# A change to a kernel

A Trainium2 kernel in Tile. Each change is traced through the code before it is run; then its result is given, and at the end why.

## The inputs

From the reference program:

~~~python
D_MODEL = 1024
BATCH = 1
SEQ = 512
DEPTH = 2
MEM_LEN = 256
EPS = 1e-6
NEG_INF = -1e30
FORCE_SCORE = 1e4
CONV_CH = 512
CONV_WIDTH = 31
NSA_HEADS = 8
NSA_KV_GROUPS = 2
NSA_HEAD_DIM = 64
CMP_BLOCK = 32
CMP_STRIDE = 16
CMP_HIDDEN = 256
SLC_BLOCK = 64
N_SELECT = 16
WINDOW = 512
NSA_QBLOCK = 64
MLA_HEADS = 4
Q_RANK = 384
KV_RANK = 256
QK_NOPE = 128
QK_ROPE = 64
V_DIM = 128
ROPE_THETA = 10000.0
ATTN_QBLOCK = 128
REL_BUCKETS = 32
REL_MAX_DIST = 128
XATTN_HEADS = 4
XATTN_HEAD_DIM = 128
FFN_HIDDEN = -(-8 * D_MODEL // (3 * 256)) * 256
IN_SIZES = (2 * CONV_CH, NSA_HEADS * NSA_HEAD_DIM, 6 * NSA_KV_GROUPS * NSA_HEAD_DIM, 3 * NSA_HEADS, Q_RANK, KV_RANK, QK_ROPE, 3 * D_MODEL)
IN_COLS = 2 * CONV_CH + NSA_HEADS * NSA_HEAD_DIM + 6 * NSA_KV_GROUPS * NSA_HEAD_DIM + 3 * NSA_HEADS + Q_RANK + KV_RANK + QK_ROPE + 3 * D_MODEL
kernel_name = 'hybrid_conformer_nsa_mla_block'
~~~

The reference program's inputs, by name, type and shape:

~~~text
x: float32 [1, 512, 1024]
mem: float32 [1, 256, 1024]
positions: int32 [1, 512]
rel_bias: float32 [32, 8]
norm_mix: float32 [2, 1024]
norm_xattn: float32 [2, 1024]
norm_mem: float32 [2, 1024]
norm_ffn: float32 [2, 1024]
norm_final: float32 [1024]
w_in: float32 [2, 1024, 6104]
conv_w: float32 [2, 31, 512]
conv_b: float32 [2, 512]
conv_ln_g: float32 [2, 512]
conv_ln_b: float32 [2, 512]
w_branch_conv: float32 [2, 512, 1024]
cmp_pos_k: float32 [2, 32, 64]
cmp_w1_k: float32 [2, 2048, 256]
cmp_b1_k: float32 [2, 256]
cmp_w2_k: float32 [2, 256, 64]
cmp_pos_v: float32 [2, 32, 64]
cmp_w1_v: float32 [2, 2048, 256]
cmp_b1_v: float32 [2, 256]
cmp_w2_v: float32 [2, 256, 64]
w_branch_nsa: float32 [2, 512, 1024]
mla_norm_q: float32 [2, 384]
mla_norm_kv: float32 [2, 256]
w_uq: float32 [2, 384, 768]
w_ukv: float32 [2, 256, 1024]
w_branch_mla: float32 [2, 512, 1024]
w_out: float32 [2, 1024, 1024]
w_xq: float32 [2, 1024, 512]
w_xkv: float32 [2, 1024, 1024]
w_xo: float32 [2, 512, 1024]
w_gate_up: float32 [2, 1024, 5632]
w_down: float32 [2, 2816, 1024]
~~~

## The kernel

This version passes the check below. Parts that the changes do not touch are left out, as marked.

~~~python
import math
from contextlib import ExitStack, nullcontext
from functools import partial
from itertools import chain, cycle, islice, product as pairs
import concourse.bass as bass
import concourse.tile as tile
from concourse import mybir
from concourse._compat import with_exitstack
F32 = mybir.dt.float32
F32R = mybir.dt.float32r
I32 = mybir.dt.int32
AF = mybir.ActivationFunctionType
OP = mybir.AluOpType
PSUM = bass.MemoryType.PSUM
DRAM = bass.MemoryType.DRAM
L = 2
T = 512
D = 1024
NT = T // 128
KD = D // 128
# ... lines 21 to 24 left out
TAPS = 31
HEADS = 8
NCMP = 31
FFN = 2816
# ... lines 29 to 35 left out
    for _ in range(n - 1):
# ... lines 37 to 43 left out
def kernel_body(ctx, tc, x, mem, positions, rel_bias, norm_mix, norm_xattn, norm_mem, norm_ffn, norm_final,
# ... lines 45 to 50 left out
    low = ctx.enter_context(tc.tile_pool(name="low", bufs=1))
# ... lines 52 to 55 left out
    dr = ctx.enter_context(tc.tile_pool(name="dr", bufs=1, space=DRAM))
# ... lines 57 to 60 left out
    def new(tag, shape=(128, 512), dt=F32, name=None):
        return (odd if tag in ODD else sb).tile(list(shape), dt, name=name or tag, tag=tag, bufs=BUFS[tag])
# ... lines 63 to 71 left out
    def hilo(hi, lo, src, scale=None):
        if scale is None:
            nc.scalar.copy(hi, src)
            nc.vector.tensor_tensor(lo, src, f(hi), op=OP.subtract)
        else:
            nc.scalar.activation(hi, src, AF.Copy, scale=scale)
            nc.vector.scalar_tensor_tensor(lo, src, scale, f(hi), op0=OP.mult, op1=OP.subtract)
# ... lines 79 to 93 left out
    def fm_blocks(w, cols, kt):
        per = 2048 // (kt * 128)
        for i in range(0, len(cols), per):
            c = cols[i:i + per]
            n = len(c)
            def parts(raw):
# ... lines 100 to 112 left out
    def fm_steps(o, wu, xs, kt, cols=((0, 512),)):
# ... lines 114 to 120 left out
        for _ in steps:
# ... lines 122 to 140 left out
    xd = dr.tile([T, D], F32, name="xd")
# ... lines 142 to 187 left out
                latest["normed"] = nc.vector.scalar_tensor_tensor(hn[i], xh, r, g[:, i * 512:(i + 1) * 512],
                                                                  op0=OP.mult, op1=OP.mult)
# ... lines 190 to 207 left out
    def turn_next(turns):
        for turned in turns.pop(0) if turns else ():
            turned(latest["product"])
    def first_tokens(x, g, raws):
# ... lines 212 to 222 left out
        def normed(t, c):
            keep(nc.vector.scalar_tensor_tensor(hn[t][c], x(t)[c], factors[t], g[:, c * 512:(c + 1) * 512],
                                                op0=OP.mult, op1=OP.mult))
        def kept_split(hi, lo, src):
            keep(nc.scalar.copy(hi, src))
            keep(nc.vector.tensor_tensor(lo, src, f(hi), op=OP.subtract))
        def turned(t, c):
            k, s = slice(4 * c, 4 * c + 4), slice(t * 128, (t + 1) * 128)
            kept_split(hTh[:, k, s], hTl[:, k, s], turn(hn[t][c], 4).rearrange("p (k c) -> p k c", k=4))
        def weights(i):
            h, lo = (new(w, (128, 1024), F32R)[:, 0:688].rearrange("p (k c) -> p k c", k=2) for w in ("wh", "wl"))
            kept_split(h, lo, raws[i // 2][:, i % 2 * 2:i % 2 * 2 + 2, :])
            return [(2 * i + j, h[:, j, :], lo[:, j, :]) for j in range(2)]
        factor(0)
        normed(0, 0)
        normed(0, 1)
# ... lines 239 to 241 left out
        normed(1, 0)
        yield weights(1)
        normed(1, 1)
# ... lines 245 to 247 left out
        normed(2, 0)
        normed(2, 1)
# ... lines 250 to 252 left out
        normed(3, 0)
        normed(3, 1)
# ... lines 255 to 265 left out
    def rotary_tables():
# ... lines 267 to 271 left out
        k = new("P", name="turns")[:, 0:128].rearrange("p (t d) -> p t d", t=NT)
# ... lines 273 to 275 left out
        for e in (17, 6, 0):
            period = 2.0 * math.pi * 2.0 ** e
            nc.vector.tensor_scalar(k, a, 1.0 / period, magic, op0=OP.mult, op1=OP.add)
            nc.vector.tensor_scalar(k, k, magic, None, op0=OP.subtract)
# ... lines 280 to 290 left out
    def bias_rows():
# ... lines 292 to 294 left out
        for c0, c1 in ((0, 512), (512, NBIAS)):
            oh = new("ca", name="oh")
# ... lines 297 to 299 left out
            s = new("ca", name="vs")
            nc.vector.tensor_copy(s[0:HEADS, 0:c1 - c0], v[0:HEADS, 0:c1 - c0])
            nc.scalar.dma_start(vd[:, c0:c1], s[0:HEADS, 0:c1 - c0])
    def back(ap, first, step, n):
        return bass.AP(tensor=ap.tensor, offset=ap.offset + first, ap=[list(x) for x in ap.ap[:-1]] + [[-step, n]])
    def tm_gemm(accs, units, ks, kt, ahead, turns):
        held = []
        def run(group, t):
            for k, wh, wl in group:
                xh, xl = ks(k)
                xh, xl = xh[:, t * 128:(t + 1) * 128], xl[:, t * 128:(t + 1) * 128]
                o = accs[t][:, 0:wh.shape[-1]]
# ... lines 312 to 314 left out
        for i, group in enumerate(units):
            held.append(group)
            if i == ahead - 1:
                for t in range(NT):
                    for g in held:
                        run(g, t)
                    turn_next(turns)
# ... lines 322 to 326 left out
    def stack_q(dst, src, odd, scale):
        a, b = (slice(64, 128), slice(0, 64)) if odd else (slice(0, 64), slice(64, 128))
        nc.scalar.activation(dst[a], src[a], AF.Copy, scale=scale)
        nc.vector.scalar_tensor_tensor(dst[b], src[a], scale, f(dst[a]), op0=OP.mult, op1=OP.subtract)
    def stack_k(da, db, src, second):
        r = slice(64, 128) if second else slice(0, 64)
        o = slice(0, 64) if second else slice(64, 128)
        nc.scalar.copy(da[r], src[r])
        nc.scalar.copy(da[o], src[r])
# ... lines 336 to 345 stand in the diff
                    yield s[dst], src, None
# ... lines 347 to 362 stand in the diff
        latest["product"] = product
        paced["due"] += paced["rate"]
        if paced["due"] >= 1.0:
            paced["due"] -= 1.0
            for dst, src, op in islice(paced["steps"], 1):
                paced["issued"] += 1
                d = nc.gpsimd.dma_start(dst, src, accum_op=op) if op else nc.gpsimd.dma_start(dst, src)
                tc.add_manual_dep(d.ins, product.ins.name, mybir.DependencyInfo(
                    mybir.DependencyClass.Sync, mybir.DependencyReason.DATA), reason="paced")
    def mix(l, x_src, g_mix, x_now, more_x, spill_x, turns):
        W = w_in[l]
        def tm_load(k0, n=4, between=lambda: None):
            def parts(raw):
                rv = raw[:, :4 * 344].rearrange("p (k c) -> p k c", k=4)
                for k in range(0, 4, n):
                    for j, c0, c1 in ((0, Z_VS, Z_KW), (128, Z_VW, Z_CQ), (280, Z_KR, Z_M)):
                        yield (rv[:, k:k + n, j:j + c1 - c0],
                               W[(k0 + k) * 128:(k0 + k + n) * 128, c0:c1].rearrange("(k p) c -> p k c", p=128))
                    if k == 0:
                        between()
            return load(parts)[:, :4 * 344].rearrange("p (k c) -> p k c", k=4)
        paced["rate"] = 0.17
        if l == 0:
            tm_raw = [tm_load(0, 2, lambda: more_x((1,)))]
            more_x((2, 3))
            tm_raw.append(tm_load(4))
        else:
# ... lines 390 to 392 left out
            for k0 in range(0, KD, 2):
                rv = next(places)[:, :2 * 344].rearrange("p (k c) -> p k c", k=2)
                for j, c0, c1 in ((0, Z_VS, Z_KW), (128, Z_VW, Z_CQ), (280, Z_KR, Z_M)):
                    nc.sync.dma_start(rv[:, :, j:j + c1 - c0],
                                      W[k0 * 128:(k0 + 2) * 128, c0:c1].rearrange("(k p) c -> p k c", p=128))
                tm_raw.append(rv)
# ... lines 399 to 408 left out
        def x_units():
            n = KD // len(tm_raw)
            for i, rv in enumerate(tm_raw):
                for k in range(0, n, 2):
                    if l == 0 and i * n + k < 6:
                        continue
                    h, lo = unit(rv[:, k:k + 2, :], (2, 344))
                    yield [(i * n + k + j, h[:, j, :], lo[:, j, :]) for j in range(2)]
        units = x_units()
        first = list(first_tokens(x_now, g_mix, tm_raw)) if l == 0 else []
# ... lines 419 to 434 left out
        V = [new("op", (128, 4, 128), F32R, name="V") for t in range(NT)]
# ... lines 436 to 448 left out
        for t in tm_gemm(accs, chain(first, units), hx, KD, 3 if l else 2, turns):
# ... lines 450 to 452 left out
            hilo(V[t][:, :, 0:64], V[t][:, :, 64:128], a[:, 0:256].rearrange("p (n c) -> p n c", n=4))
            nc.scalar.copy(kraw[:, t * 64:(t + 1) * 64], a[:, 280:344])
        us = [None] * 4
        def conv_steps(m):
            for i, wu in enumerate(fm_blocks(W, [Z_A + m * 128, Z_B + m * 128], KD)):
                p = bank("mm")
                yield from fm_steps(p, wu, hx, KD)
# ... lines 460 to 463 left out
            th = new("ca", name="th")
            nc.scalar.activation(th, p, AF.Tanh, scale=0.5)
            nc.vector.scalar_tensor_tensor(u[:, TAPS - 1:], th, 1.0, pa, op0=OP.add, op1=OP.mult)
            c = us[m] = new("ca", name="ca")
            tc.cur_priority += 100000
# ... lines 469 to 642 left out
        def scales():
# ... lines 644 to 653 left out
            for c0 in (0, 128):
                w = new("wh", (128, 1024), F32R), new("wl", (128, 1024), F32R)
                for k in range(2):
                    hilo(w[0][:, k * 512:(k + 1) * 512].rearrange("p (h c) -> p h c", h=4),
                         w[1][:, k * 512:(k + 1) * 512].rearrange("p (h c) -> p h c", h=4), rv[:, k, :, c0:c0 + 128])
                wk.append(w)
            yield rk
        def keys(h):
            p = bank(next(idle))
            for k in range(2):
                c = slice(k * 512 + h * 128, k * 512 + (h + 1) * 128)
# ... lines 665 to 668 left out
            hilo(kn[h][0], kn[h][1], kf)
        def values():
            for t in range(NT):
                p = bank(next(idle))
                s = slice(t * 128, (t + 1) * 128)
                for k in range(2):
                    c = slice(k * 512, (k + 1) * 512)
                    mm3(p, ckvT[k][0][:, s], ckvT[k][1][:, s], wk[1][0][:, c], wk[1][1][:, c], k == 0, k == 1)
                Vm[t] = (new("op", dt=F32R), new("op", dt=F32R))
                hilo(Vm[t][0], Vm[t][1], p, rst[:, 4 + t:5 + t])
# ... lines 679 to 683 left out
        def head_scores(h):
            P = [None] * NT
            for i in range(NT - 1, -1, -1):
                n = (i + 1) * 128
                q = slice(i * 128, (i + 1) * 128)
# ... lines 689 to 706 left out
        def head_mix(h, P):
            for j in range(NT - 1, -1, -1):
# ... lines 709 to 711 left out
                r = slice(j * 128, 512)
                ph, pl = new("PTh", dt=F32R), new("PTl", dt=F32R)
                hilo(ph[:, r], pl[:, r], tp[:, r])
                if j == NT - 1:
                    nc.gpsimd.memset(f(ph[:, 0:j * 128]), 0.0)
                def products(j=j, r=r, ph=ph, pl=pl):
                    c = slice(h * 128, (h + 1) * 128)
# ... lines 719 to 726 left out
                    if j == 0:
                        o_mla.append((new("op", dt=F32R, name="om"), new("op", dt=F32R, name="om")))
                        hilo(o_mla[h][0], o_mla[h][1], pvs[h])
# ... lines 730 to 732 left out
        def conv_stats(t):
# ... lines 734 to 743 left out
            nc.vector.tensor_scalar(c, tp, mv[:, 0:1], mv[:, 3:4], op0=OP.subtract, op1=OP.mult)
            cn.append(c)
# ... lines 746 to 748 left out
        def conv_swish(m):
# ... lines 750 to 752 left out
            y = new("ca", name="cy")
            th = new("u", (128, T + TAPS - 1), name="cth")
            nc.scalar.activation(y, tp, AF.Identity, bias=lb[:, m:m + 1], scale=lg[:, m:m + 1])
            nc.scalar.activation(th[:, 0:T], tp, AF.Tanh, bias=hb[:, 4 + m:5 + m], scale=hb[:, m:m + 1])
            nc.vector.scalar_tensor_tensor(y, th[:, 0:T], 1.0, y, op0=OP.add, op1=OP.mult)
            cS.append((new("op", dt=F32R), new("op", dt=F32R)))
            hilo(cS[m][0], cS[m][1], y, 0.5)
        def split4(src):
            r = []
            for k in range(4):
                r.append((new("op", dt=F32R), new("op", dt=F32R)))
                hilo(r[k][0], r[k][1], src[k])
# ... lines 765 to 770 stand in the diff
                p = bank("mm")
                yield from fm_steps(p, next(blocks), hx, KD)
                gt = new("gm")
                nc.scalar.activation(gt, p, AF.Tanh, scale=0.5)
                ahead.append(gt)
            ahead = []
            yield from gate()
            for m in range(KD):
                if m + 1 < KD:
                    yield from gate()
# ... lines 781 to 789 left out
                for k in range(4):
                    yield
                    mm3(y, wh[:, k, e:e + 128], wl[:, k, e:e + 128], act[k][0], act[k][1], k == 0, k == 3)
                gt = ahead.pop(0)
                if b == 2:
                    acc.append(new("op", name="acc"))
# ... lines 796 to 805 stand in the diff
        def begin(g, i):
            if g not in tables:
                tables[g] = []
                for r in range(2):
                    tab = new("gB" if g == 1 and r == 0 else "BT", (128, 2, 512))
                    nc.sync.dma_start(tab, bass.AP(tensor=vd.tensor, offset=vd.offset + (4 * g + 2 * r) * NBIAS,
                                                   ap=[[1, 128], [NBIAS, 2], [1, 512]]))
                    tables[g].append(tab)
            return g24[:, i, g * 12:(g + 1) * 12].rearrange("p (h b) -> p h b", b=3), tables[g]
        def compressed_scores(g, i):
            until(f"group {g}")
            gates, BT = begin(g, i)
            q = slice(i * 128, (i + 1) * 128)
# ... lines 819 to 827 left out
            for r in range(2):
                h2 = slice(2 * r, 2 * r + 2)
                nc.vector.tensor_tensor(Av[:, h2, 0:nb], Sv[:, h2, 0, 0:nb], back(BT[r], 96 + 128 * i, 16, nb), op=OP.add)
# ... lines 831 to 833 left out
            nc.vector.tensor_tensor(Av[:, :, 0:nb], Av[:, :, 0:nb],
                                    m4[:, 0:4, None].to_broadcast([128, 4, nb]), op=OP.subtract)
# ... lines 836 to 844 left out
        def branch_scores(g, i, b, hs):
            gates, BT = begin(g, i)
            q = slice(i * 128, (i + 1) * 128)
# ... lines 848 to 853 left out
            P = []
            for h0 in range(0, m, per):
                group = range(h0, min(h0 + per, m))
                S = bank("s")
                p = new("P")
                for k in group:
                    c = slice((k - h0) * n, (k - h0 + 1) * n)
                    nc.tensor.matmul(S[:, c], Q2[4 * g + hs[k]][:, q], ka[:, 0:n], start=True, stop=False)
                    nc.tensor.matmul(S[:, c], Q2[4 * g + hs[k]][:, q], kb[:, 0:n], start=False, stop=True)
                for k in group:
                    h = hs[k]
                    c = slice((k - h0) * n, (k - h0 + 1) * n)
                    nc.vector.tensor_tensor_reduce(out=p[:, c], in0=S[:, c], in1=back(BT[h // 2][:, h % 2, :], n - 1, 1, n),
# ... lines 867 to 870 left out
                    P.append(p[:, c])
# ... lines 872 to 878 left out
        def compressed_mix(g, i, P):
# ... lines 880 to 882 left out
            pc = new("PTh", dt=F32R)
            nc.gpsimd.memset(f(pc[64:128]), 0.0)
            hilo(pc[0:32], pc[32:64], tp[0:32])
# ... lines 886 to 891 left out
        def branch_mix(g, i, b, hs, P):
            m = len(hs)
            per = 4 // m
            for j0 in range(0, i + 1, per):
# ... lines 896 to 902 left out
                ph, pl = new("PTh", dt=F32R), new("PTl", dt=F32R)
                hilo(ph[:, 0:w], pl[:, 0:w], tp[:, 0:w])
                def products(js=js, ph=ph, pl=pl):
                    o = pvs[g, i][:, hs[0] * 128:(hs[0] + m) * 128]
                    last = b == 1 and js[-1] == i and hs[-1] == 3
                    for j in js:
                        c = slice((j - js[0]) * m * 128, (j - js[0] + 1) * m * 128)
                        nc.tensor.matmul(o, V[j][:, 2 * b + g, :], ph[:, c], start=False, stop=False)
                        nc.tensor.matmul(o, V[j][:, 2 * b + g, :], pl[:, c], start=False, stop=last and j == i)
                    if last:
# ... lines 913 to 978 left out
        for t in range(NT):
            p = bank(next(idle))
            s = slice(t * 128, (t + 1) * 128)
# ... lines 982 to 987 left out
            qrot.append(qr)
# ... lines 989 to 1005 left out
        for g in range(2):
            for i in range(NT - 1, -1, -1):
                units.append((compressed_scores, compressed_mix, (g, i)))
# ... lines 1009 to 1013 left out
        def start(n):
            nonlocal started
            while started < min(n, len(units)):
                P = None
                scores, _, args = units[started]
                for P in scores(*args):
                    yield
                ready.append(P)
                started += 1
        paced["rate"] = 0.17
        for _ in start(1):
# ... lines 1025 to 1027 left out
        for u, (_, mix, args) in enumerate(units):
            scores = start(u + 2 if u < 3 else u + 3)
            for now in mix(*args, ready[u]):
# ... lines 1031 to 1034 left out
            for _ in scores:
# ... lines 1036 to 1039 left out
        paced["rate"] = 0.17
        run(merge_steps(1, w_branch_nsa[l], split4([o_nsa[0][:, k, :] for k in range(4)])))
        return fin, vT[:, 173:181]
    def raw_halves():
        return cycle([v[:, i] for v in [new("raw", (128, 2, 1024)) for _ in range(2)] for i in range(2)])
    def row_units(w, kt):
        places = raw_halves()
        for k in range(kt):
            v = next(places)
            nc.sync.dma_start(v, w[k * 128:(k + 1) * 128, :])
            h, lo = unit(v, (1024,))
            yield k, h, lo
    def residual(acts, kt, w, xs, after, tail=2, then={}):
        tags = ("t", "t", "s", "s", "mm", "mm", "mm", "pv")
        accs = [bank(tag) for tag in tags]
        held = []
        def tokens(a, t):
            if len(a.shape) == 3:
                return a[:, t // 2, t % 2 * 128:(t % 2 + 1) * 128]
            return a[:, t * 128:(t + 1) * 128]
        def run(group, t):
            for c in range(2):
                for k, wh, wl in group:
                    xh, xl = (tokens(a, t) for a in acts(k))
                    o = accs[2 * t + c]
                    r = slice(c * 512, (c + 1) * 512)
                    nc.tensor.matmul(o, xh, wh[:, r], start=k == 0, stop=False)
                    nc.tensor.matmul(o, xh, wl[:, r], start=False, stop=False)
                    tick(nc.tensor.matmul(o, xl, wh[:, r], start=False, stop=k == kt - 1))
        for u in row_units(w, kt):
            then.get(u[0], lambda: None)()
            held.append(u)
            if len(held) > tail:
                g = [held.pop(0)]
                for t in range(NT):
                    run(g, t)
        for t in range(NT):
            run(held, t)
            for c in range(2):
                nc.vector.tensor_tensor(xs[t][c], xs[t][c], accs[2 * t + c], op=OP.add)
            after(t)
    def load_x(src, xs, tiles=range(NT), queues=(nc.sync, nc.sync)):
        for t in tiles:
            hs = []
            for c in range(2):
                h = new("op", name="x")
                latest["x"] = queues[c].dma_start(h, src[t * 128:(t + 1) * 128, c * 512:(c + 1) * 512])
# ... lines 1087 to 1109 stand in the diff
            nc.vector.tensor_tensor(o, a, b, op=op)
        def later(o, a, op=OP.add):
            tc.cur_priority += 100000
            add(o, o, a, op)
            tc.cur_priority -= 100000
        def done(i, t, p):
            x, y = xs[t], xs[2 + t]
# ... lines 1117 to 1125 left out
            elif i == 3:
                add(U[t], U[t], p)
                later(x[1], U[t], OP.subtract)
                later(y[1], U[t], OP.subtract)
            elif i == 4:
                add(x[1], x[1], p, OP.subtract)
                after(t)
            elif i == 5:
                add(y[0], y[0], p)
                add(y[1], y[1], p, OP.subtract)
                before(2 + t)
# ... lines 1137 to 1143 stand in the diff
            accs = [bank(tag) for tag in tags[i]]
            then = []
            def run(n, u, t):
                for k in range(u[0].shape[1]):
                    j = 2 * n + k
                    xh, xl = (v[:, k, t * 128:(t + 1) * 128] for v in side[n])
                    nc.tensor.matmul(accs[t], xh, u[0][:, k, :], start=j == 0, stop=False)
                    nc.tensor.matmul(accs[t], xh, u[1][:, k, :], start=False, stop=False)
                    tick(nc.tensor.matmul(accs[t], xl, u[0][:, k, :], start=False, stop=j == nj - 1))
            held = []
            for n in range(N):
                j = 2 * n
                m = min(2, nj - j)
                v = next(places).rearrange("p (k c) -> p k c", k=2)[:, 0:m]
                nc.sync.dma_start(v, w[:, j:j + m, :])
                held.append((n, unit(v, (m, 512))))
                then.append(ahead(n))
                if n + hold < N:
                    for t in range(2):
                        run(*held[0], t)
                    held = []
                elif i < 6 or n == N - 1:
# ... lines 1166 to 1171 stand in the diff
            if i == 0:
                more_x()
            for t in range(2):
                done(i, t, accs[t])
            if i == 0:
                side = e21
            else:
                side = then
    def spill(xs):
        for t in range(NT):
            for c in range(2):
                nc.gpsimd.dma_start(xd[t * 128:(t + 1) * 128, c * 512:(c + 1) * 512], xs[t][c])
    xin = x[0]
    x_src = xin
    xs = load_x(xin, [], (0,), (nc.sync, nc.scalar))
    with tc.issue_after(latest["x"].ins):
        g_mix = load_gain(norm_mix[0])
# ... lines 1189 to 1195 stand in the diff
        xs = load_x(x_src, [])
        mT = [(new("op", dt=F32R), new("op", dt=F32R)) for _ in range(4)]
        if l == 0:
            hn = []
            for t in range(2):
                hs = []
                for c in range(2):
                    h = new("P", name="mr")
                    nc.sync.dma_start(h, mem[0, t * 128:(t + 1) * 128, c * 512:(c + 1) * 512])
                    hs.append(h)
                hn.append(norm_rows(hs, None))
        for i in range(4):
            if l == 0:
# ... lines 1209 to 1213 left out
                h = new("ca", name="mt")
# ... lines 1215 to 1218 left out
                nc.sync.dma_start(m, md[i])
            for k in range(2):
                c = slice(k * 256, (k + 1) * 256)
                hilo(mT[i][0][:, c], mT[i][1][:, c], m[:, c], g_mem[:, 2 * i + k:2 * i + k + 1])
        def mx(k):
            return [w[:, (k % 2) * 256:(k % 2 + 1) * 256] for w in mT[k // 2]]
# ... lines 1225 to 1233 stand in the diff
            p = bank("mm")
            for k in range(KD):
                a, b = mx(k)
                mm3(p[:, 0:256], wu[0][:, k, :], wu[1][:, k, :], a, b, k == 0, k == KD - 1)
            c = slice((h % 2) * 256, (h % 2 + 1) * 256)
            hilo(kx[h // 2][0][:, c], kx[h // 2][1][:, c], p[:, 0:256])
            turn_next(turns)
        qx = []
        blocks = fm_blocks(w_xq[l], [128 * h for h in range(4)], KD)
        def queries():
            p = bank("mm")
            fm_gemm(p, next(blocks), hx, KD)
            qx.append((new("op", dt=F32R, name="qx"), new("op", dt=F32R, name="qx")))
            hilo(qx[-1][0], qx[-1][1], p)
        sc = 128 ** -0.5
        def probabilities(m):
            P = []
            for i in range(NT):
                q = slice(i * 128, (i + 1) * 128)
                S = bank("s")
                for o in range(2):
                    c = slice(o * 256, (o + 1) * 256)
# ... lines 1256 to 1262 left out
                for o in range(2):
                    c = slice(o * 256, (o + 1) * 256)
# ... lines 1265 to 1267 left out
                for o in range(2):
                    c = slice(o * 256, (o + 1) * 256)
                    nc.vector.tensor_scalar(p[:, c], p[:, c], s[:, 6 + o:7 + o], None, op0=OP.mult)
                P.append(p)
            return P
        ox = []
        def mixed(m, P):
            for o in range(2):
                h = 2 * m + o
                pv = bank("pv")
                for t in range(2):
# ... lines 1279 to 1282 left out
                    ph, pl = new("ca", dt=F32R, name="phx"), new("ca", dt=F32R, name="plx")
                    hilo(ph, pl, tp)
                    hc = slice(h * 128, (h + 1) * 128)
                    mm3(pv, vx[t][0][:, hc], vx[t][1][:, hc], ph, pl, t == 0, t == 1)
                ox.append((new("op", dt=F32R, name="ox"), new("op", dt=F32R, name="ox")))
                hilo(ox[h][0], ox[h][1], pv)
# ... lines 1289 to 1294 left out
        vx = [(new("op", dt=F32R, name="vx"), new("op", dt=F32R, name="vx")) for _ in range(2)]
        pm = [bank("mm"), bank("mm")]
        for k0 in range(0, KD, 4):
# ... lines 1298 to 1300 left out
            for k1 in range(0, 4, 2):
                wh, wl = unit(rv[:, k1:k1 + 2, :], (2, 512))
                for k2 in range(2):
                    k = k0 + k1 + k2
                    a, b = mx(k)
                    for t in range(2):
                        s = slice(t * 128, (t + 1) * 128)
                        mm3(pm[t], a[:, s], b[:, s], wh[:, k2, :], wl[:, k2, :], k == 0, k == KD - 1)
        for t in range(2):
            hilo(vx[t][0], vx[t][1], pm[t])
        mixed(0, P0)
        P1 = probabilities(1)
        mixed(1, P1)
        hlow = new("o8", (128, 4, 512), name="hlow")
        hhigh = [new("BT", (128, 2, 512), name="hhigh") for _ in range(2)]
        keep = [[(hlow, 0)], [(hhigh[0], 0), (hhigh[1], 2)]]
        residual(lambda k: ox[k], 4, w_xo[l], xs, lambda t: norm_to_hT(xs[t], g_f, t, keep))
        for t in range(NT):
            for c in range(2):
# ... lines 1320 to 1327 stand in the diff
        quarter = iter([h[:, k:k + 2, 256:512] for h in (hTh, hTl) for k in (0, 2)])
        shared = {"o8": [], "BT": []}
        def home(tags, dt):
            tag = next(tags)
            if tag == "h":
                return next(quarter)
            if tag in shared:
                if not shared[tag]:
                    n = 4 if tag == "o8" else 2
# ... lines 1337 to 1342 left out
        kept = []
        def act_slot(m):
            if m % 4 == 0:
                kinds = [(plain, F32)] * 2 + [(halved, F32R)] * 2
                if m + 4 <= FFN // 128:
                    group = [[home(*kind) for kind in kinds] for _ in range(2)]
                else:
                    group = [[t[:, i:i + 1, :] for t in (home(*kind) for kind in kinds[::2]) for i in range(2)]
                             for _ in range(2)]
                kept.append(group)
            return [v[:, m % 4 // 2, :] for v in kept[-1][m % 2]]
        def keep_act(m, a, b, sign=1.0):
            d = act_slot(m)
            for i in range(2):
                q = slice(i * 256, (i + 1) * 256)
# ... lines 1358 to 1370 stand in the diff
            k2 = slice(2 * kk, 2 * kk + 2)
            r11, r12 = hlow[:, k2, q0], hlow[:, k2, q1]
            r21, r22 = hhigh[kk][:, :, q0], hhigh[kk][:, :, q1]
            t = [new("P", (128, 2, 256), name="t") for _ in range(4)]
            tc.cur_priority += 100000
            nc.vector.tensor_tensor(t[0], r11, r12, op=OP.subtract)
            nc.vector.tensor_tensor(t[2], r22, r12, op=OP.subtract)
            nc.vector.scalar_tensor_tensor(t[1], t[0], -1.0, r22, op0=OP.mult, op1=OP.subtract)
            nc.vector.scalar_tensor_tensor(t[3], t[1], -1.0, r21, op0=OP.mult, op1=OP.subtract)
            for i in range(4):
                h, lo = new("op", (128, 2, 256), F32R, name="rh"), new("op", (128, 2, 256), F32R, name="rl")
                hilo(h, lo, t[i])
                for k in range(2):
                    rT[i][2 * kk + k] = h[:, k, :], lo[:, k, :]
            tc.cur_priority -= 100000
        token_sums(0)
        cols = [0, 128, FFN, FFN + 128]
        pg = {}
        for i, wu in enumerate(fm_blocks(w_gate_up[l], cols, KD)):
            m = i % 2
            p = bank("mm")
            fm_gemm(p, wu, hx, KD, ((0, 256), (256, 512)))
# ... lines 1393 to 1403 left out
        def product(o, w, j, xs4):
            c = slice(j * 128, (j + 1) * 128)
# ... lines 1406 to 1415 left out
        side = lambda i: lambda k: rT[i][k]
        W = w_gate_up[l]
# ... lines 1418 to 1422 left out
        def split(v):
            return unit(v, (4, 256))
        for m in range(2, FFN // 128, 2):
            c = m * 128
            p1 = [bank("mm") for _ in range(2)]
            p26 = [bank("t") for _ in range(2)]
            p75 = [bank("s") for _ in range(2)]
            p43 = [bank("mm"), bank("pv")]
            ka, kb, g = ([new("P", name="k") for _ in range(2)] for _ in range(3))
            gate0 = fetch(W, c, 0)
            u = split(gate0)
# ... lines 1434 to 1436 left out
            s01 = fetch(sums[0], c - 256, 0)
            u = split(s01)
            for j in range(2):
                product(p75[j][:, q1], u, j, side(0))
            gate1 = fetch(W, c, 4)
            u = split(gate1)
# ... lines 1443 to 1445 left out
            u = split(s01)
            nc.vector.tensor_tensor(gate1, gate1, s01, op=OP.add)
            for j in range(2):
                product(p26[j][:, q1], u, j, side(1))
                nc.vector.tensor_tensor(halves(ka[j]), halves(p26[j]), twice(g[j][:, q0]), op=OP.add)
            u = split(gate1)
            for j in range(2):
                product(p43[j][:, q1], u, j, x22)
            u = split(fetch(sums[2], c - 256, 0))
            for j in range(2):
                product(p75[j][:, q0], u, j, side(2))
                nc.vector.tensor_tensor(halves(kb[j]), halves(p75[j]), twice(ka[j][:, q1]), op=OP.add)
                nc.vector.tensor_tensor(ka[j][:, q1], p75[j][:, q1], kb[j][:, q0], op=OP.add)
                nc.scalar.activation(ka[j][:, q0], ka[j][:, q0], AF.Silu)
            u = split(fetch(W, FFN + c, 4))
            for j in range(2):
                product(p43[j][:, q0], u, j, side(3))
                nc.vector.tensor_tensor(g[j], p43[j], kb[j], op=OP.add)
                nc.scalar.activation(g[j][:, q1], g[j][:, q1], AF.Silu)
# ... lines 1465 to 1471 stand in the diff
            def after(t):
                turns.append(norm_then_turn(xs[t], g_next, t, begun=begun.get(t)))
        else:
            def before(t):
                begun[t] = second_squared(xs[t])
                scaled[t] = new("ca", name="xg")
                if t == 2:
                    nc.vector.tensor_tensor(scaled[t], xs[t][1], g_next[:, 512:1024], op=OP.mult)
                else:
                    nc.vector.scalar_tensor_tensor(scaled[t], xs[t][1], -0.5, g_next[:, 512:1024], op0=OP.mult, op1=OP.mult)
                    nc.scalar.activation(warm[:, 0:1], begun[t][0][:, 1:2], AF.Sqrt)
            def after(t):
                rows = slice(t * 128, (t + 1) * 128)
                if t < 2:
                    for c, h in enumerate(norm_rows(xs[t], g_next)):
# ... lines 1487 to 1489 left out
                square(ss, xs[t], hn, 0)
                r = rstd_of(ss, 2) if t == 2 else rstd_refined(ss)
                nc.vector.scalar_tensor_tensor(hn[0], xs[t][0], r, g_next[:, 0:512], op0=OP.mult, op1=OP.mult)
                if t == 2:
                    nc.vector.tensor_scalar(g_next[:, 0:512], g_next[:, 0:512], -0.5, None, op0=OP.mult)
                nc.sync.dma_start(out[0, rows, 0:512], hn[0])
# ... lines 1496 to 1502 stand in the diff
        g_mix = g_next
_INS = ['x', 'mem', 'positions', 'rel_bias', 'norm_mix', 'norm_xattn', 'norm_mem', 'norm_ffn', 'norm_final',
        'w_in', 'conv_w', 'conv_b', 'conv_ln_g', 'conv_ln_b', 'w_branch_conv',
        'cmp_pos_k', 'cmp_w1_k', 'cmp_b1_k', 'cmp_w2_k', 'cmp_pos_v', 'cmp_w1_v', 'cmp_b1_v', 'cmp_w2_v',
        'w_branch_nsa', 'mla_norm_q', 'mla_norm_kv', 'w_uq', 'w_ukv', 'w_branch_mla', 'w_out',
        'w_xq', 'w_xkv', 'w_xo', 'w_gate_up', 'w_down']
_OUTS = [((1, T, D), 'float32')]
# ... lines 1510 to 1527 left out
def kernel(**inputs):
# ... lines 1529 to 1531 left out
    from concourse import mybir as _mybir
    from concourse.bass_utils import run_bass_kernel_spmd as _run
    nc = _bacc.Bacc("TRN2", target_bir_lowering=False, num_devices=1)
    arrays, args = {}, []
    given = {name: inputs[name] for name in _INS} | {f"c_{k}": v for k, v in constants().items()}
    for name, a in given.items():
        a = _np.ascontiguousarray(a)
        arrays[f"in_{name}_dram"] = a
        args.append(nc.dram_tensor(f"in_{name}_dram", a.shape, _mybir.dt.from_np(a.dtype), kind="ExternalInput").ap())
    for i, (shape, dtype) in enumerate(_OUTS):
        dt = _mybir.dt.from_np(_np.dtype(dtype))
        args.append(nc.dram_tensor(f"out_{i}_dram", shape, dt, kind="ExternalOutput").ap())
# ... lines 1544 to 1547 left out
~~~

## The check

Each version is built for the chip and then run in the instruction-level simulator with its race detector on. The run must end, and the outputs must be finite and agree with the reference within bounds. A version can fail by a data race, a semaphore race, a deadlock, NaN or inf, wrong values, a read of memory that it has not written, or a refusal by the build. The simulator fills memory that was never written with NaN and refuses most reads of bytes that still belong to an earlier tile. Tile gives a tile its slot at its first write; tiles of one tag take their slots in the order in which the code first writes them, while other ready work may be reordered; a deadlock over slots is found when the kernel is built.

## Change 1, to the kernel above

~~~diff
--- before.py
+++ after.py
@@ -336,10 +336,11 @@
         nc.vector.tensor_tensor(db[r], src[r], f(da[r]), op=OP.subtract)
         nc.scalar.copy(db[o], db[r])
     def summed(l):
-        W, V = w_gate_up[l], w_down[l]
+        W, V, O = w_gate_up[l], w_down[l], w_out[l]
         n, rows = FFN - 256, 64
         up = {i: dr.tile([512, n], F32, name=f"up{l}_{i}") for i in (0, 2)}
         down = {i: dr.tile([128, FFN // 256, 512], F32, name=f"down{l}_{i}") for i in range(4)}
+        mixed = {i: dr.tile([128, D // 256, 512], F32, name=f"mixed{l}_{i}") for i in range(4)}
         def added(s, w):
             for dst, src in ((0, w[1][0]), (2, w[0][0]), (1, w[0][0]), (3, w[0][1])):
                 if dst in s:
@@ -347,16 +348,27 @@
             for dst, src in ((0, w[1][1]), (2, w[1][0]), (1, s[0]), (3, s.get(1))):
                 if dst in s:
                     yield s[dst], src, OP.add
+        def rows_of(V, sums):
+            for j in range(V.shape[0] // 256):
+                yield from added({i: t[:, j, :] for i, t in sums.items()},
+                                 [[V[(2 * j + e) * 128:(2 * j + e + 1) * 128, o:o + 512] for e in range(2)]
+                                  for o in (0, 512)])
         def steps():
+            yield from rows_of(O, mixed)
             for r, c in pairs(range(0, 512, rows), (0, n // 2)):
                 yield from added({i: t[r:r + rows, c:c + n // 2] for i, t in up.items()},
                                  [[W[q + r:q + r + rows, o + 256 + c:o + 256 + c + n // 2] for q in (0, 512)]
                                   for o in (0, FFN)])
-            for j in range(FFN // 256):
-                yield from added({i: t[:, j, :] for i, t in down.items()},
-                                 [[V[(2 * j + e) * 128:(2 * j + e + 1) * 128, o:o + 512] for e in range(2)]
-                                  for o in (0, 512)])
-        return up, down, steps()
+            yield from rows_of(V, down)
+        return up, down, mixed, steps()
+    def combine(group):
+        (b11, b12), (b21, b22) = (h[0:2] for h in group)
+        tc.cur_priority += 100000
+        nc.vector.tensor_tensor(b11, b11, b12, op=OP.subtract)
+        nc.vector.tensor_tensor(b21, b22, b21, op=OP.subtract)
+        nc.vector.tensor_tensor(b21, b21, b11, op=OP.add)
+        nc.vector.tensor_tensor(b12, b22, b12, op=OP.subtract)
+        tc.cur_priority -= 100000
     latest = {}
     paced = {"due": 0.0, "rate": 0.0, "issued": 0, "steps": iter(())}
     def tick(product):
@@ -765,6 +777,16 @@
             return r
         acc = []
         fin = []
+        def keep_mix(m, y):
+            if m % 4 == 0:
+                fin.append([[new("op", (128, 2, 256), dt, name="mix") for dt in (F32, F32, F32R, F32R)] for _ in range(2)])
+            d = [v[:, m % 4 // 2, :] for v in fin[-1][m % 2]]
+            for i in range(2):
+                q = slice(i * 256, (i + 1) * 256)
+                nc.vector.tensor_tensor(d[i], acc[m][:, q], y[:, q], op=OP.add)
+            hilo(d[2], d[3], d[0], 0.5)
+            if m % 4 == 3:
+                combine(fin[-1])
         def merge_steps(b, w, act):
             blocks = fm_blocks(W, [Z_M + b * D + 128 * m for m in range(KD)], KD)
             def gate():
@@ -796,10 +818,10 @@
                     nc.vector.scalar_tensor_tensor(acc[m], gt, 1.0, y, op0=OP.add, op1=OP.mult)
                     continue
                 nc.vector.scalar_tensor_tensor(gt, gt, 1.0, y, op0=OP.add, op1=OP.mult)
-                nc.vector.tensor_tensor(acc[m], acc[m], gt, op=OP.add)
                 if b == 1:
-                    fin.append((new("op", dt=F32R), new("op", dt=F32R)))
-                    hilo(fin[m][0], fin[m][1], acc[m], 0.5)
+                    keep_mix(m, gt)
+                else:
+                    nc.vector.tensor_tensor(acc[m], acc[m], gt, op=OP.add)
         o_nsa = []
         pvs = {}
         tables = {}
@@ -1087,23 +1109,20 @@
                 hs.append(h)
             xs.append(hs)
         return xs
-    def down_residual(W, sums, kept, xs, more_x, before, after, turns, hold):
+    def block_residual(W, sums, kept, split, xs, more_x, before, after, turns, hold):
         N = len(kept)
         low = slice(0, 512), slice(512, 1024)
         quarters = W.rearrange("(j e p) c -> e p j c", e=2, p=128)
         b11, b12, b21, b22 = ([k[e][i] for k in kept] for e in range(2) for i in range(2))
         e11, e21 = ([(k[e][2], k[e][3]) for k in kept] for e in range(2))
-        def split(v):
-            h, lo = (new("op", (128, 2, 256), F32R, name=n)[:, 0:v.shape[1], :] for n in ("th", "tl"))
-            hilo(h, lo, v)
-            return h, lo
         def fourth(n):
             v = new("P", (128, 2, 256), name="t2")[:, 0:b11[n].shape[1], :]
             nc.vector.scalar_tensor_tensor(v, b11[n], -1.0, b22[n], op0=OP.mult, op1=OP.subtract)
-            return split(v)
-        parts = [(quarters[0][:, :, low[0]], lambda n: None), (quarters[1][:, :, low[0]], fourth), (sums[1], lambda n: split(b12[n])),
-                 (sums[2], lambda n: split(b21[n])), (quarters[1][:, :, low[1]], lambda n: split(b11[n])),
-                 (sums[0], lambda n: split(b22[n])), (sums[3], lambda n: None)]
+            return split(v, 2, n)
+        parts = [(quarters[0][:, :, low[0]], lambda n: None), (quarters[1][:, :, low[0]], fourth),
+                 (sums[1], lambda n: split(b12[n], 3, n)), (sums[2], lambda n: split(b21[n], 4, n)),
+                 (quarters[1][:, :, low[1]], lambda n: split(b11[n], 5, n)), (sums[0], lambda n: split(b22[n], 6, n)),
+                 (sums[3], lambda n: None)]
         tags = (("t", "t"), ("s", "s"), ("mm", "mm"), ("mm", "pv"), ("t", "t"), ("s", "s"), ("mm", "mm"))
         U = [None] * 2
         def add(o, a, b, op=OP.add):
@@ -1137,7 +1156,7 @@
             else:
                 add(y[0], y[0], p)
                 after(2 + t)
-        nj = FFN // 256
+        nj = W.shape[0] // 256
         side = e11
         places = latest["places"] = raw_halves()
         for i, (w, ahead) in enumerate(parts):
@@ -1166,6 +1185,8 @@
                     for t in range(2):
                         for h in held:
                             run(*h, t)
+                        if i == 6 and t == 0 and N == 2:
+                            turn_next(turns)
                     held = []
                 if i == 5 and n in (2, 3):
                     turn_next(turns)
@@ -1189,7 +1210,7 @@
         asked = nc.scalar.dma_start(ident, c_ident)
     with tc.issue_after(asked.ins):
         nc.scalar.activation(warm, mhalf, AF.Square)
-    sums, down_sums, paced["steps"] = summed(0)
+    sums, down_sums, mix_sums, paced["steps"] = summed(0)
     turns = []
     for l in range(L):
         fin, g_mem = mix(l, x_src, g_mix, lambda t: xs[t], lambda tiles: load_x(xin, xs, tiles), lambda: spill(xs), turns)
@@ -1225,9 +1246,21 @@
         g_x = load_gain(norm_xattn[l])
         def normed(t):
             turns.append(norm_then_turn(xs[t], g_x, t))
-            if t > 1:
-                turn_next(turns)
-        residual(lambda k: fin[k], KD, w_out[l], xs, normed)
+        homes = {}
+        def mix_home(i, n):
+            if i in (2, 6):
+                t = new("BT", (128, 2, 512), F32R, name="side")
+                return t[:, 0], t[:, 1]
+            if i == 3:
+                if n == 0:
+                    homes[i] = new("o8", (128, 4, 512), F32R, name="side")
+                return homes[i][:, 2 * n], homes[i][:, 2 * n + 1]
+            return [new(tag, dt=F32R, name="side") for tag in (("PTh", "PTl") if i == 4 else ("ca", "ca"))]
+        def mix_split(v, i, n):
+            h, lo = (t.rearrange("p (k c) -> p k c", k=2) for t in mix_home(i, n))
+            hilo(h, lo, v, 0.5)
+            return h, lo
+        block_residual(w_out[l], mix_sums, fin, mix_split, xs, lambda: None, lambda t: None, normed, turns, 2)
         show(f"xmix{l}_0", xs[0][0])
         kx = [(new("PTh", dt=F32R, name="kx"), new("PTl", dt=F32R, name="kx")) for _ in range(2)]
         for h, wu in enumerate(fm_blocks(w_xkv[l], [128 * h for h in range(4)], KD)):
@@ -1320,8 +1353,8 @@
                 nc.gpsimd.dma_start(xd[t * 128:(t + 1) * 128, c * 512:(c + 1) * 512], xs[t][c])
         show(f"xx{l}_0", xs[0][0])
         last = l == L - 1
-        assert paced["issued"] >= 64
-        paced["rate"] = 0.07
+        assert paced["issued"] >= 96
+        paced["rate"] = 0.12
         g_next = load_gain(norm_final if last else norm_mix[l + 1])
         plain = iter(["op"] * 12 + ["u"] * 2 + ["o8"] * 4 + ["BT"] * 4)
         halved = iter(["op"] * 8 + ["ca"] * 4 + ["PTh", "PTl"] * 2 + ["gm"] * 2 + ["h"] * 4)
@@ -1358,13 +1391,7 @@
                 nc.vector.scalar_tensor_tensor(d[i], a[:, q], sign, b[:, q], op0=OP.mult, op1=OP.mult)
             hilo(d[2], d[3], d[0])
             if m % 4 == 3 or m == FFN // 128 - 1:
-                (b11, b12), (b21, b22) = (h[0:2] for h in kept[-1])
-                tc.cur_priority += 100000
-                nc.vector.tensor_tensor(b11, b11, b12, op=OP.subtract)
-                nc.vector.tensor_tensor(b21, b22, b21, op=OP.subtract)
-                nc.vector.tensor_tensor(b21, b21, b11, op=OP.add)
-                nc.vector.tensor_tensor(b12, b22, b12, op=OP.subtract)
-                tc.cur_priority -= 100000
+                combine(kept[-1])
         q0, q1 = slice(0, 256), slice(256, 512)
         rT = [[None] * 4 for _ in range(4)]
         def token_sums(kk):
@@ -1465,7 +1492,7 @@
                 keep_act(m + j, g[j], ka[j], -1.0)
         assert not list(paced["steps"])
         if not last:
-            sums, next_down, paced["steps"] = summed(1)
+            sums, next_down, mix_sums, paced["steps"] = summed(1)
             paced["issued"], paced["rate"] = 0, 0.0
             def before(t):
                 pass
@@ -1496,7 +1523,12 @@
                 nc.scalar.activation(hn[1], scaled[t], AF.Copy, scale=r)
                 nc.scalar.dma_start(out[0, rows, 512:1024], hn[1])
         xs, begun, scaled = [], {}, {}
-        down_residual(w_down[l], down_sums, kept, xs, lambda: load_x(xd, xs), before, after, turns, 3 if last else 2)
+        def down_split(v, i, n):
+            h, lo = (new("op", (128, 2, 256), F32R, name=n)[:, 0:v.shape[1], :] for n in ("th", "tl"))
+            hilo(h, lo, v)
+            return h, lo
+        block_residual(w_down[l], down_sums, kept, down_split, xs, lambda: load_x(xd, xs), before, after, turns,
+                       3 if last else 2)
         if not last:
             down_sums = next_down
         x_src = xd
~~~

### Trace

1. The diff, hunk by hunk.
- `summed`: adds `O = w_out[l]` and four DRAM tiles `mixed` [128, 4, 512]. `rows_of` replaces the inline loop; `mixed` is summed first, then `up`, then `down`. Returns four values.
- `combine`: moved out of `keep_act`, in-place Vector work on four F32 tiles.
- `keep_mix`: 16 `op` tiles (128, 2, 256) in two groups.
- `merge_steps`: for b == 1 the accumulate goes through `keep_mix`.
- `block_residual`: takes `split`; `nj = W.shape[0] // 256`; an extra `turn_next` in part 6 when N == 2.
- `mix_home`/`mix_split`: side operands in `BT`, `o8`, `PTh`/`PTl`, `ca`; replaces `residual` for `w_out`.
- The pace assertion goes 64 to 96, the rate 0.07 to 0.12; `keep_act` calls `combine`; `down_split` keeps the old split body.

2. `mixed` writes. `rows_of(O, mixed)` has j = 0..3 (1024 // 256 = 4). At j = 0 it reads rows 0:128 and 128:256; at j = 3, rows 768:896 and 896:1024. Columns are 0:512 and 512:1024. Each source is 128 x 512, as is `t[:, j, :]`. `added` yields four copies and four second operations on the same destinations, 8 per j, so 32 steps. This is the formula of `down`, whose last j = 10 ends at row 2816.

3. Are those sums traced before they are read? They are the first 32 steps. At rate 0.17 they need about 189 ticks. The merges alone run three branches of eight blocks through gate and branch products with KD = 8 and 4 steps, besides the conv blocks and the other projections. Where each tick is made is mostly left out, but the printed sizes exceed 189 widely. The sync load is a tracked read of a DRAM tile whose last writer is an accumulating Pool DMA, so Tile waits for its completion. The Trainium skill requires that wait, and Tile supplies it. In layer 1 `summed(1)` sets `mix_sums` before `mix` starts, and only `mix` of layer 1 and later code uses it.

4. Pace counts. `up`: 8 row blocks times 2 halves, 4 steps each (destinations 0 and 2 only) = 64. With 32 that is 96, the new assertion, so `up` is complete before `fetch(sums[0], ...)`. `down`: 11 x 8 = 88, total 184 against 152 before. From the assertion to `assert not list(paced["steps"])` there are 10 trips of seven products by two j by four k, about 560 ticks, plus 32 or 64 of the opening blocks. If each k ticks once, 624 ticks issue 74 steps at 0.12 against 43 at 0.07. So about 110 must be issued beforehand, where the passing code needed about 109. The new residual has 7 x 4 x 2 = 56 ticks against 8 x 4 x 2 = 64, 1.4 steps fewer at 0.17. The extra 32 steps are offset by 31 more in the gate phase. Nearly balanced, but the exact counts lie in omitted lines; a small chance of a tripped assertion remains.

5. Layout of `fin`. Block m goes to group m // 4, row `fin[-1][m % 2]`, slot `m % 4 // 2`. m = 0: e 0, slot 0. m = 3: e 1, slot 1. m = 6: group 1, e 0, slot 1, so j = 3. `quarters` uses "(j e p)", so block 6 is j = 3, e = 0, the same. N = 2, nj = 4, m = min(2, 4 - 2n) = 2 in both trips. `fin[n][e][i]` is token half i, and e11/e21 are items 2 and 3 of e = 0 and 1. Both slots are written before `combine` at m = 3 and 7.

6. Is 0.5 applied once everywhere? `hilo(d[2], d[3], d[0], 0.5)` halves e11 and e21. d[0], d[1] stay unscaled through `combine`; `fourth` forms -b11 - b22 unscaled, and `mix_split` halves it and the other four sides. Each side is halved exactly once. `combine` follows the splits that read d[0] in trace order, so the write after read is tracked whatever `tc.cur_priority` is. For b == 1, `acc + gt` is formed in halves q = 0:256 and 256:512, replacing the removed sum; for b == 0 the old sum remains and b == 2 continues before it.

7. Sides by part. Part 1 makes side 2 (`BT`, one per n), part 2 side 3 (one `o8`, slices 0,1 for n = 0 and 2,3 for n = 1), part 3 side 4 (`PTh`, `PTl`), part 4 side 5 (`ca`, four), part 5 side 6 (`BT`, two). `homes[3]` is made at n = 0, before n = 1 reads the name, and `homes` is fresh per layer. Every view is 128 x 512 rearranged to (2, 256), matching v. Operands are SBUF F32R written by Scalar copy and Vector, then read by matmul; legal.

8. Can slots deadlock? Side 2's `BT` tiles are consumed in part 2, long before side 6 wants them; the code later holds two `hhigh` and further `BT` tiles, so two exist. The `kept` plan holds four `ca` and two of each of `PTh` and `PTl`. `kx` takes PTh/PTl after part 4 consumed side 4. If the norm tiles after part 4 share `ca`, they wait for part 5's matmuls, which precede the first turn on TensorE. No cycle appears.

9. The `op` tag. While b = 1 runs, the peak is at m = 5: 8 act + 3 acc + 16 fin = 27, against 25 before at m = 7. After it, fin 16 + xs 8 + mT 8 = 32, the same as before. The gate phase holds 20 kept and 16 `rh`/`rl` = 36 tiles, read to its end, so at least 36 slots exist. 27 fits. The tag of `U` is left out; two more would still fit in 36.

10. Loop flow with N = 2, hold = 2. For i < 6, n + 2 < 2 is false and `i < 6` runs the held group each trip. For i = 6, n = 0 holds; n = 1 runs both groups, t = 0 then t = 1. Start is j == 0, stop j == 3, once per accumulator. The banks are t,t / s,s / mm,mm / mm,pv / t,t / s,s / mm,mm, unchanged.

11. Turns. After part 4, `normed(0)` and `normed(1)` are queued. `i == 5 and n in (2, 3)` never holds for N = 2. In part 6, t = 0 pops turn 0, whose rows were final at part 4's `after`. `normed(2)` and `normed(3)` follow, leaving three. The `kx` loop has four heads with a `turn_next` each, so all are popped before `queries` reads `hx`. At most three norm sets are outstanding; before, also three (0, 1, 2 ahead of the first pop). The bank tag of `turn` is left out, but the same turns ran inside part 5 in the down version.

12. Names. In `down_split` the generator's `n` is local and shadows the index only there. `split` inside `block_residual` is the parameter and `fourth` passes (v, 2, n). `combine(kept[-1])` takes the same slices as the removed text. All `summed` callers unpack four values, and `down_sums = next_down` stays. `t.rearrange` on a whole tile is not otherwise seen in the print; Bass describes it on tensors.

13. Weighing. No race, shape, scale or slot fault was found. The riskiest new access is the load of `mix_sums` in part 2, closed by `yield from rows_of(O, mixed)` coming first, with the tracked DRAM dependency. The residual doubt is the pace assertions, followed by hidden slot counts. The forecast is a pass.

Verdict before the run: it passes the check (chance of passing: 78 in 100).

### Result

The version passed the check. It also gave the right result on a Trainium2 chip.

## Why change 1 passed

A near version produced NaN or inf:

~~~text
NonfiniteError: down0_1_151 has 131072 nan elements, 100%
~~~

From that version to this one:

~~~diff
--- before.py
+++ after.py
@@ -1354,6 +1354,6 @@
         show(f"xx{l}_0", xs[0][0])
         last = l == L - 1
-        print("ISS", l, paced["issued"], paced["due"])
-        paced["rate"] = 0.07
+        assert paced["issued"] >= 96
+        paced["rate"] = 0.12
         g_next = load_gain(norm_final if last else norm_mix[l + 1])
         plain = iter(["op"] * 12 + ["u"] * 2 + ["o8"] * 4 + ["BT"] * 4)
@@ -1491,5 +1491,5 @@
                 nc.scalar.activation(g[j][:, q1], g[j][:, q1], AF.Silu)
                 keep_act(m + j, g[j], ka[j], -1.0)
-        print("LEFT", l, paced["issued"], len(list(paced["steps"])))
+        assert not list(paced["steps"])
         if not last:
             sums, next_down, mix_sums, paced["steps"] = summed(1)
~~~

The riskiest place is the pace of the Pool sums. The change adds 32 steps for `mixed`, ahead of 64 for `up` and 88 for `down`: 184 in all. They are issued only as `tick` advances, so the added steps push the `down` steps later. Two things keep this right: `paced["rate"] = 0.12` in the gate phase, and `assert not list(paced["steps"])`, which stops the build if any step is left. The earlier `assert paced["issued"] >= 96` counts the steps of `mixed` and `up`; it stands before the reads of `up` but after those of `mixed`.

The near version kept 0.07 and printed `len(list(paced["steps"]))` instead. That call drains the generator without issuing a DMA, so leftover sums were dropped silently. The message names `down0_1_151`, the DRAM tile `down0_1`, with 131072 NaN elements, 100%. That is 128 x 2 x 512, exactly one load `w[:, j:j + m, :]` with m = 2 in `block_residual`: two whole blocks never written. At about 624 ticks, 0.07 gives 43 steps and 0.12 gives 74; the tick count rests partly on left-out lines, and how many steps were left is not printed.

The rule comes from the code and the message: every yielded step must be issued before its sum is read, and the simulator fills unwritten memory with NaN.

The trace in hindsight. The forecast was right. Step 4 decided it: 32 + 64 + 88 = 184 steps, the 0.12 rate and the final assertion. Step 13 ranked the load of `mix_sums` as riskiest, while the near version failed on `down`; it did keep the pace as its remaining doubt. Steps 3 and 4 rested on left-out lines for where ticks are made, step 8 on hidden slot counts and norm tags, step 9 on the tag of `U`, step 11 on the bank tag of `turn`, step 12 on `t.rearrange` over a whole tile. The pass settles that both pace assertions hold, that the slots suffice and that the rearrange builds. The chip run separately gave the right result.

To carry over. When a change adds steps to a paced generator, recount the total against the ticks times the rate before each reader, and check that leftover steps stop the build instead of being drained unissued.
